# A change to a kernel

A Trainium2 kernel in Tile. Each change is traced through the code before it is run; then its result is given, and at the end why.

## The inputs

From the reference program:

~~~python
D_MODEL = 1024
BATCH = 1
SEQ = 1024
DEPTH = 1
PLE_DIM = 256
CONV_HEADS = 8
CONV_HEAD_DIM = 64
CONV_WIDTH = CONV_HEADS * CONV_HEAD_DIM
CONV_K = 3
MLA_HEADS = 8
Q_LORA = 256
KV_LORA = 128
QK_NOPE = 64
QK_ROPE = 32
V_HEAD = 64
MLA_WIDTH = MLA_HEADS * V_HEAD
D_MIX = CONV_WIDTH + MLA_WIDTH
D_IN = 3 * CONV_WIDTH + Q_LORA + KV_LORA + QK_ROPE
D_FF = 2816
FFN_CONV_K = 3
Q_BLOCK = 128
ROPE_THETA = 10000.0
EPS = 1e-6
kernel_name = "hybrid_shortconv_mla_convffn_ple"
_first_inputs = setup_inputs
_narrow_inputs = setup_inputs
~~~

The reference program's inputs, by name, type and shape:

~~~text
x: float32 [1, 1024, 1024]
p: float32 [1, 1, 1024, 256]
norm_mix_g: float32 [1, 1024]
w_in: float32 [1, 1024, 1952]
conv_w: float32 [1, 3, 512]
q_norm_g: float32 [1, 256]
w_uq: float32 [1, 256, 768]
kv_norm_g: float32 [1, 128]
w_ukv: float32 [1, 128, 1024]
w_o: float32 [1, 1024, 1024]
norm_ffn_g: float32 [1, 1024]
w_up: float32 [1, 1024, 5632]
ffn_conv_w: float32 [1, 3, 5632]
ffn_conv_b: float32 [1, 5632]
w_down: float32 [1, 2816, 1024]
ple_norm_g: float32 [1, 1024]
w_ple_gate: float32 [1, 1024, 1024]
w_ple_proj: float32 [1, 256, 1024]
final_norm_g: float32 [1024]
~~~

## The kernel

This version passes the check below. Lines that stand in the diff are not repeated here, as marked.

~~~python
from contextlib import ExitStack
import concourse.bass as bass
import concourse.tile as tile
from concourse import mybir
from concourse._compat import with_exitstack
F32 = mybir.dt.float32
FR = mybir.dt.float32r
AF = mybir.ActivationFunctionType
ALU = mybir.AluOpType
AX = mybir.AxisListType
P = 128
S = 1024
D = 1024
H = 8
NC_ = D // P
# ... lines 16 to 95 stand in the diff
        tt(out=s, in0=s, in1=v, op=ALU.mult)
        ts(out=s, in0=s, scalar1=-0.5, scalar2=1.5, op0=ALU.mult, op1=ALU.add)
# ... lines 98 to 116 stand in the diff
            act(out=t, in_=src, func=AF.Copy, scale=vc(w + 1))
        else:
            act(out=t, in_=src, func=AF.Identity, scale=vc(w + 1), bias=vc(bias))
# ... lines 120 to 247 stand in the diff
        mm(p, kvh[:, c], vwl, start=False, stop=False)
        mm(p, kvl[:, c], vwh, start=False, stop=True)
# ... lines 250 to 446 stand in the diff
    pos = np.arange(S, dtype=np.float32)
    inv = (np.float32(10000.0) ** (-np.arange(0, dim, 2, dtype=np.float32) / np.float32(dim))).astype(np.float32)
    ang = pos[None, :] * inv[:, None]
    cos, sin = np.cos(ang), np.sin(ang)
    c = np.zeros((P, S + P), np.float32)
    c[0:64, 0:S] = 1.0
    c[64:80, 0:S] = cos
    c[80:96, 0:S] = cos
    c[96:112, 0:S] = -sin
    c[112:128, 0:S] = sin
    c[:, S:] = np.eye(P, dtype=np.float32)
    return c
def kernel(**inputs):
    import numpy as np
    import concourse.bacc as bacc
    from concourse.bass_utils import run_bass_kernel_spmd
    a = {k: np.asarray(v) for k, v in inputs.items()}
    cat = np.concatenate
    def chunks(w):
        return w.reshape(-1, P, w.shape[1])
    def unit(w):
        return np.ascontiguousarray(chunks(w).transpose(1, 0, 2)).reshape(P, -1)
    def units_dk(w, per):
        k, n = w.shape[0] // P, w.shape[1] // P
        t = w.reshape(k, P, n // per, per, P).transpose(2, 1, 3, 0, 4)
        return [t[i].reshape(P, -1) for i in range(n // per)]
    w_in, w_o, w_up, w_dn = a["w_in"][0], a["w_o"][0], a["w_up"][0], a["w_down"][0]
    us = []
    for b in range(4):
        for o in (0, 1024, 512):
            us.append(unit(w_in[:, o + b * P:o + b * P + P]))
    us += units_dk(w_o[0:512], 2)
    us += units_dk(w_o[512:1024], 2)
# ... lines 480 to 488 stand in the diff
    us += units_dk(a["w_ple_proj"][0], 4)
    def swap(w):
        return cat([w[..., 16:32], w[..., 0:16]], -1)
    kr = w_in[:, 1920:1952]
    wlat = cat([w_in[:, 1536:1952], swap(kr)], 1).reshape(NC_, P, 448)
    uq = a["w_uq"][0].reshape(2, P, H, 96)
    uq = cat([uq, swap(uq[..., 64:96])], -1)
    uq = uq.reshape(2, P, 4, 256).transpose(2, 1, 0, 3).reshape(4, P, 512)
    ukv = a["w_ukv"][0].reshape(P, H, 2, 64).transpose(0, 2, 1, 3).reshape(P, 1024)
    def col(v):
        return v.reshape(-1, P).T
    def convw(w):
        n = w.shape[1] // P
        return w.reshape(3, n, P).transpose(2, 1, 0)
    fw = convw(a["ffn_conv_w"][0]).reshape(P, 2, NFF, 3).transpose(0, 2, 1, 3).reshape(P, -1)
    fb = col(a["ffn_conv_b"][0]).reshape(P, 2, NFF).transpose(0, 2, 1).reshape(P, -1)
    vecs = cat([col(a["norm_mix_g"][0]), col(a["norm_ffn_g"][0]), col(a["ple_norm_g"][0]),
                col(a["final_norm_g"]), col(a["q_norm_g"][0]), col(a["kv_norm_g"][0]),
                convw(a["conv_w"][0]).reshape(P, -1), fw, fb], 1)
    arrs = {
        "xT": a["x"][0].T.reshape(NC_, P, S),
# ... lines 510 to 515 stand in the diff
        "cst": _constants(),
    }
    nc = bacc.Bacc("TRN2", target_bir_lowering=False, num_devices=1, dynamic_dma_scratch_size=1024)
    arrays, args = {}, []
    for k, v in arrs.items():
        v = np.ascontiguousarray(v)
        assert v.dtype == np.float32
# ... lines 523 to 529 stand in the diff
    return np.ascontiguousarray(o.reshape(D, S).T).reshape(1, S, D)
~~~

## The check

Each version is built for the chip and then run in the instruction-level simulator with its race detector on. The run must end, and the outputs must be finite and agree with the reference within bounds. A version can fail by a data race, a semaphore race, a deadlock, NaN or inf, wrong values, a read of memory that it has not written, or a refusal by the build. The simulator fills memory that was never written with NaN and refuses most reads of bytes that still belong to an earlier tile. Tile gives a tile its slot at its first write; tiles of one tag take their slots in the order in which the code first writes them, while other ready work may be reordered; a deadlock over slots is found when the kernel is built.

## Change 1, to the kernel above

~~~diff
--- before.py
+++ after.py
@@ -16,80 +16,110 @@
 NFF = 22
 EPS = 1e-6
 SCALE = 96.0 ** -0.5
-GROUPS = [4, 4, 4, 4, 4, 2]
+GROUPS = [4, 4, 4, 4, 3, 3]
 V_MIX, V_FFN, V_PLE, V_FIN, V_Q, V_KV, V_CW, V_FW, V_FB = 0, 8, 16, 24, 32, 34, 35, 47, 179
 NV = 223
-U_CONV, U_OC, U_OM, U_UP, U_DN, U_GATE, U_PROJ, NU = 0, 12, 16, 20, 64, 86, 94, 96
+U_CONV, U_OC, U_OM, U_UP, U_GATE, U_PROJ = 0, 12, 16, 20, 64, 72
 @with_exitstack
-def tile_block(ctx, tc, xT, pT, wlat, wun, wuq, wukv, vecs, cst, out):
+def tile_block(ctx, tc, xT, pT, wlat, wun, wdn, wuq, wukv, vecs, cst, out):
     nc = tc.nc
     mm = nc.tensor.matmul
     act = nc.scalar.activation
     tt = nc.vector.tensor_tensor
+    ptt = nc.gpsimd.tensor_tensor
     stt = nc.vector.scalar_tensor_tensor
-    const = ctx.enter_context(tc.tile_pool(name="const", bufs=1, side="left"))
-    wp = ctx.enter_context(tc.tile_pool(name="wp", bufs=2, side="left"))
-    tmp = ctx.enter_context(tc.tile_pool(name="tmp", bufs=6, side="left"))
-    ps = ctx.enter_context(tc.tile_pool(name="ps", bufs=3, space=bass.MemoryType.PSUM))
-    dram = ctx.enter_context(tc.tile_pool(name="dram", bufs=1, space=bass.MemoryType.DRAM))
+    ctx.enter_context(tc.manual_schedule(engines={mybir.EngineType.PE}))
     def pool(name, side, bufs=1):
         st = ExitStack()
         p = st.enter_context(tc.tile_pool(name=name, bufs=bufs, side=side, reuse_waits="tile"))
         return p, st.close
-    def ft(nm="t"):
-        return tmp.tile([P, S], F32, name="tmp")
+    const, const_done = pool("const", "left")
+    wp, wp_done = pool("wp", "left", 2)
+    tmp, tmp_done = pool("tmp", "left", 4)
+    ps = ctx.enter_context(tc.tile_pool(name="ps", bufs=2, space=bass.MemoryType.PSUM))
+    dram = ctx.enter_context(tc.tile_pool(name="dram", bufs=1, space=bass.MemoryType.DRAM))
+    f = lambda t: t.bitcast(F32)
+    HALF = [slice(0, 512), slice(512, 1024)]
+    tpool = [tmp]
+    def ft(dt=F32, shape=None):
+        return tpool[0].tile(shape or [P, S], dt, name="tmp")
     def big():
         return ps.tile([P, S], F32, name="big")
     def small():
-        return ps.tile([P, 512], F32, name="small", bufs=2)
-    f = lambda t: t.bitcast(F32)
+        return ps.tile([P, 512], F32, name="small", bufs=4)
+    def halves(p):
+        return [p[:, s] for s in HALF]
+    def pieces(acc):
+        if isinstance(acc, list):
+            return [(acc[i], HALF[i]) for i in range(2)]
+        return [(acc, slice(0, S))]
+    clock = [0.0]
+    later = []
+    def defer(us, fn):
+        later.append((clock[0] + us, len(later), fn))
+    def tick(us):
+        clock[0] += us
+        while True:
+            due = [x for x in later if x[0] <= clock[0]]
+            if not due:
+                return
+            x = min(due)
+            later.remove(x)
+            x[2]()
+    def flush():
+        while later:
+            x = min(later)
+            later.remove(x)
+            x[2]()
     vec = const.tile([P, NV], F32, name="vec")
     nc.scalar.dma_start(out=vec, in_=vecs)
     ident = const.tile([P, P], F32, name="ident")
-    nc.scalar.dma_start(out=ident, in_=cst[:, S:S + P])
     ones = const.tile([P, 1], F32, name="ones")
     nc.vector.memset(ones, 1.0)
     onesr = const.tile([P, P], FR, name="onesr")
     nc.vector.memset(f(onesr), 1.0)
     def vc(i):
         return vec[:, i:i + 1]
+    def load_raw(src, n=1024, eng=None):
+        raw = wp.tile([P, n], F32, name="wraw", bufs=3)
+        (eng or nc.sync).dma_start(out=raw, in_=src)
+        return raw
     def load_unit(src, n=1024):
-        raw = wp.tile([P, n], F32, name="wraw", bufs=3)
-        nc.sync.dma_start(out=raw, in_=src)
+        raw = load_raw(src, n)
         wh = wp.tile([P, n], FR, name="whi")
         wl = wp.tile([P, n], FR, name="wlo")
         act(out=wh, in_=raw, func=AF.Copy)
-        nc.gpsimd.tensor_tensor(out=wl, in0=raw, in1=f(wh), op=ALU.subtract)
+        ptt(out=wl, in0=raw, in1=f(wh), op=ALU.subtract)
         return wh, wl
-    def gemm(p, wh, wl, xh, xl, first, last):
-        for h in range(2):
-            s = slice(h * 512, h * 512 + 512)
-            mm(p[:, s], wh, xh[:, s], start=first, stop=False)
-        for h in range(2):
-            s = slice(h * 512, h * 512 + 512)
-            mm(p[:, s], wh, xl[:, s], start=False, stop=False)
-        for h in range(2):
-            s = slice(h * 512, h * 512 + 512)
-            mm(p[:, s], wl, xh[:, s], start=False, stop=last)
-    def unit_gemm(u, xh, xl):
-        wh, wl = load_unit(wun[u])
-        p = big()
-        n = len(xh)
-        for k in range(n):
-            c = slice(k * P, k * P + P)
-            gemm(p, wh[:, c], wl[:, c], xh[k], xl[k], k == 0, k == n - 1)
-        return p
-    def rbc(ss, dim, name):
+    def gemm(acc, wh, wl, xh, xl, first, last, sl=HALF):
+        hv = acc if isinstance(acc, list) else halves(acc)
+        for p, s in zip(hv, sl):
+            mm(p, wh, xh[:, s], start=first, stop=False)
+        for p, s in zip(hv, sl):
+            mm(p, wh, xl[:, s], start=False, stop=False)
+        for p, s in zip(hv, sl):
+            mm(p, wl, xh[:, s], start=False, stop=last)
+        tick(0.648 * len(sl))
+    def blocks(acc, w, base, xh, xl, ks, n):
+        for k in ks:
+            c = slice((base + k) * P, (base + k) * P + P)
+            gemm(acc, w[0][:, c], w[1][:, c], xh[k], xl[k], k == 0, k == n - 1)
+    def unit_gemm(u, xh, xl, acc=None):
+        w = load_unit(wun[u])
+        acc = acc or big()
+        blocks(acc, w, 0, xh, xl, range(8), 8)
+        return acc
+    def rbc_a(ss, dim, n=8):
         p8 = small()
-        for t in range(8):
+        for t in range(n):
             mm(p8[:, t:t + 1], ss[:, t * P:t * P + P], ones, start=True, stop=True)
-        v = const.tile([P, 8], F32, name="rv", bufs=2)
-        s = const.tile([P, 8], F32, name="rs", bufs=2)
-        y = const.tile([P, 8], F32, name="ry", bufs=2)
-        yh = const.tile([P, 8], FR, name="ryh", bufs=2)
-        yl = const.tile([P, 8], F32, name="ryl", bufs=2)
+        v = const.tile([P, 8], F32, name="rv", bufs=2)[:, 0:n]
+        s = const.tile([P, 8], F32, name="rs", bufs=2)[:, 0:n]
+        y = const.tile([P, 8], F32, name="ry", bufs=2)[:, 0:n]
+        yh = const.tile([P, 8], FR, name="ryh", bufs=2)[:, 0:n]
+        yl = const.tile([P, 8], F32, name="ryl", bufs=2)[:, 0:n]
         ts = nc.vector.tensor_scalar
-        ts(out=v, in0=p8[:, 0:8], scalar1=1.0 / dim, scalar2=EPS, op0=ALU.mult, op1=ALU.add)
+        ts(out=v, in0=p8[:, 0:n], scalar1=1.0 / dim, scalar2=EPS, op0=ALU.mult, op1=ALU.add)
         act(out=s, in_=v, func=AF.Sqrt)
         nc.vector.reciprocal(out=y, in_=s)
         tt(out=s, in0=y, in1=y, op=ALU.mult)
@@ -98,19 +128,28 @@
         tt(out=y, in0=y, in1=s, op=ALU.mult)
         nc.vector.tensor_copy(out=yh, in_=y)
         tt(out=yl, in0=y, in1=f(yh), op=ALU.subtract)
-        dh = tmp.tile([P, 8, P], FR, name="tmp")
-        dl = tmp.tile([P, 8, P], FR, name="tmp")
-        idb = ident.unsqueeze(1).to_broadcast([P, 8, P])
-        tt(out=dh, in0=idb, in1=f(yh).unsqueeze(2).to_broadcast([P, 8, P]), op=ALU.mult)
-        nc.gpsimd.tensor_tensor(out=dl, in0=idb, in1=yl.unsqueeze(2).to_broadcast([P, 8, P]), op=ALU.mult)
-        pb = big()
-        for h in range(2):
-            mm(pb[:, h * 512:h * 512 + 512], onesr, dh[:, h * 4:h * 4 + 4, :], start=True, stop=False)
-        for h in range(2):
-            mm(pb[:, h * 512:h * 512 + 512], onesr, dl[:, h * 4:h * 4 + 4, :], start=False, stop=True)
-        r = const.tile([P, S], F32, name="rbc", bufs=2)
-        nc.scalar.copy(out=r, in_=pb)
+        dh = ft(FR, [P, 8, P])[:, 0:n]
+        dl = ft(FR, [P, 8, P])[:, 0:n]
+        idb = ident.unsqueeze(1).to_broadcast([P, n, P])
+        tt(out=dh, in0=idb, in1=f(yh).unsqueeze(2).to_broadcast([P, n, P]), op=ALU.mult)
+        tt(out=dl, in0=idb, in1=yl.unsqueeze(2).to_broadcast([P, n, P]), op=ALU.mult)
+        return dh, dl
+    def rbc_b(dh, dl, pl, n=8):
+        r = pl.tile([P, S], F32, name="rbc")[:, 0:n * P] if pl else None
+        for h in range(n // 4):
+            p = small()
+            c = slice(h * 4, h * 4 + 4)
+            mm(p, onesr, dh[:, c, :], start=True, stop=False)
+            mm(p, onesr, dl[:, c, :], start=False, stop=True)
+            if pl is None:
+                return p
+            nc.scalar.copy(out=r[:, HALF[h]], in_=p)
         return r
+    def rbc(ss, dim, pl, wait_a, wait_b, then, n=8):
+        def a():
+            dh, dl = rbc_a(ss, dim, n)
+            defer(wait_b, lambda: then(rbc_b(dh, dl, pl, n)))
+        defer(wait_a, a)
     def conv3(src, w, bias):
         t = ft()
         if bias is None:
@@ -120,128 +159,144 @@
         stt(out=t[:, 1:S], in0=src[:, 0:S - 1], scalar=vc(w), in1=t[:, 1:S], op0=ALU.mult, op1=ALU.add)
         stt(out=t[:, 0:S - 1], in0=src[:, 1:S], scalar=vc(w + 2), in1=t[:, 0:S - 1], op0=ALU.mult, op1=ALU.add)
         return t
-    def split(src, hi, lo):
+    def split(src, hi, lo, eng=None):
         nc.scalar.copy(out=hi, in_=src)
-        nc.gpsimd.tensor_tensor(out=lo, in0=src, in1=f(hi), op=ALU.subtract)
+        (eng or nc.gpsimd).tensor_tensor(out=lo, in0=src, in1=f(hi), op=ALU.subtract)
     def split_gain(x, g, hi, lo):
         act(out=hi, in_=x, func=AF.Copy, scale=g)
         stt(out=lo, in0=x, scalar=g, in1=f(hi), op0=ALU.mult, op1=ALU.subtract)
-    def square_acc(ss, x, first):
+    def square_acc(ss, x, first, eng=None):
         if first:
             act(out=ss, in_=x, func=AF.Square)
         else:
-            q = ft()
+            q = ft()[:, 0:x.shape[1]]
             act(out=q, in_=x, func=AF.Square)
-            nc.gpsimd.tensor_tensor(out=ss, in0=ss, in1=q, op=ALU.add)
+            (eng or nc.gpsimd).tensor_tensor(out=ss, in0=ss, in1=q, op=ALU.add)
+    def times(out_, acc, b):
+        for p, s in pieces(acc):
+            tt(out=out_[:, s], in0=p, in1=b[:, s], op=ALU.mult)
     latp, lat_done = pool("latp", "left")
-    ycp, yc_done = pool("ycp", "right")
     hp, h_done = pool("hp", "right")
     rawp, raw_done = pool("rawp", "right")
+    qh = [latp.tile([P, S], FR, name=f"qh{i}") for i in range(2)]
+    ql = [latp.tile([P, S], FR, name=f"ql{i}") for i in range(2)]
+    kvh = latp.tile([P, S], FR, name="kvh")
+    kvl = latp.tile([P, S], FR, name="kvl")
     T = latp.tile([P, S], F32, name="ropet")
-    nc.scalar.dma_start(out=T, in_=cst[:, 0:S])
+    kth = [latp.tile([P, S], FR, name=f"kth{i}") for i in range(3)]
+    ktl = [latp.tile([P, S], FR, name=f"ktl{i}") for i in range(3)]
     hh = [hp.tile([P, S], FR, name=f"hh{c}") for c in range(NC_)]
     hl = [hp.tile([P, S], FR, name=f"hl{c}") for c in range(NC_)]
     ss = rawp.tile([P, S], F32, name="ss")
     pq = [big(), big()]
-    pkv = big()
+    pkv = [small(), small()]
     pkr = [small(), small()]
     for c in range(NC_):
         x = ft()
         nc.sync.dma_start(out=x, in_=xT[c])
-        raw = wp.tile([P, 448], F32, name="wraw", bufs=3)
-        nc.scalar.dma_start(out=raw, in_=wlat[c])
+        raw = load_raw(wlat[c], 448, nc.scalar if c == 0 else nc.sync)
+        if c == 1:
+            nc.sync.dma_start(out=ident, in_=cst[:, S:S + P])
         wh = wp.tile([P, 512], FR, name="whi")
         wl = wp.tile([P, 384], FR, name="wlo")
         nc.vector.tensor_copy(out=wh[:, 0:384], in_=raw[:, 0:384])
         nc.vector.tensor_copy(out=wh[:, 448:512], in_=raw[:, 384:448])
+        split_gain(x, vc(V_MIX + c), hh[c], hl[c])
         tt(out=wl, in0=raw[:, 0:384], in1=f(wh)[:, 0:384], op=ALU.subtract)
         tt(out=wh[:, 384:448], in0=raw[:, 384:448], in1=f(wh)[:, 448:512], op=ALU.subtract)
-        split_gain(x, vc(V_MIX + c), hh[c], hl[c])
         square_acc(ss, x, c == 0)
         a, z = c == 0, c == NC_ - 1
         gemm(pq[0], wh[:, 0:128], wl[:, 0:128], hh[c], hl[c], a, z)
         gemm(pq[1], wh[:, 128:256], wl[:, 128:256], hh[c], hl[c], a, z)
         gemm(pkv, wh[:, 256:384], wl[:, 256:384], hh[c], hl[c], a, z)
         for h in range(2):
-            mm(pkr[h], wh[:, 384:512], hh[c][:, h * 512:h * 512 + 512], start=a, stop=False)
+            mm(pkr[h], wh[:, 384:512], hh[c][:, HALF[h]], start=a, stop=False)
         for h in range(2):
-            mm(pkr[h], wh[:, 384:512], hl[c][:, h * 512:h * 512 + 512], start=False, stop=z)
+            mm(pkr[h], wh[:, 384:512], hl[c][:, HALF[h]], start=False, stop=z)
+        tick(0.87)
+    nc.sync.dma_start(out=T, in_=cst[:, 0:S])
     rawq = [rawp.tile([P, S], F32, name=f"rawq{i}") for i in range(2)]
     rawkv = rawp.tile([P, S], F32, name="rawkv")
     rawkr = rawp.tile([P, S], F32, name="rawkr")
-    for i in range(2):
-        nc.scalar.copy(out=rawq[i], in_=pq[i])
-    nc.vector.tensor_copy(out=rawkv, in_=pkv)
+    nc.vector.tensor_copy(out=rawq[0], in_=pq[0])
+    nc.scalar.copy(out=rawq[1], in_=pq[1])
     krt = ft()
     for h in range(2):
-        s = slice(h * 512, h * 512 + 512)
+        s = HALF[h]
+        nc.scalar.copy(out=rawkv[:, s], in_=pkv[h])
         nc.scalar.copy(out=krt[64:128, s], in_=pkr[h][0:64])
         tt(out=rawkr[64:128, s], in0=pkr[h][64:128], in1=krt[64:128, s], op=ALU.add)
-    r1 = rbc(ss, D, "mix")
-    qh = [latp.tile([P, S], FR, name=f"qh{i}") for i in range(2)]
-    ql = [latp.tile([P, S], FR, name=f"ql{i}") for i in range(2)]
-    kvh = latp.tile([P, S], FR, name="kvh")
-    kvl = latp.tile([P, S], FR, name="kvl")
-    kth = [latp.tile([P, S], FR, name=f"kth{i}") for i in range(2)]
-    ktl = [latp.tile([P, S], FR, name=f"ktl{i}") for i in range(2)]
-    def lat_scale():
-        for t in rawq + [rawkv]:
-            nc.gpsimd.tensor_tensor(out=t, in0=t, in1=r1, op=ALU.mult)
-        tt(out=rawkr[64:128], in0=rawkr[64:128], in1=r1[64:128], op=ALU.mult)
+    def lat_norm(rows, dim, g, his, los):
+        ssx = ft()
+        for i, t in enumerate(rows):
+            square_acc(ssx, t, i == 0)
+        def then(r):
+            for i, t in enumerate(rows):
+                stt(out=t, in0=t, scalar=vc(g + i), in1=r, op0=ALU.mult, op1=ALU.mult)
+                split(t, his[i], los[i])
+        rbc(ssx, dim, rawp, 8.0, 8.0, then)
+    r1 = [None]
+    def lat_q():
+        for t in rawq:
+            ptt(out=t, in0=t, in1=r1[0], op=ALU.mult)
+        lat_norm(rawq, 256, V_Q, qh, ql)
+    def lat_kv():
+        ptt(out=rawkv, in0=rawkv, in1=r1[0], op=ALU.mult)
+        lat_norm([rawkv], 128, V_KV, [kvh], [kvl])
+    def lat_kr():
+        tt(out=rawkr[64:128], in0=rawkr[64:128], in1=r1[0][64:128], op=ALU.mult)
         tt(out=rawkr[64:128], in0=rawkr[64:128], in1=T[64:128], op=ALU.mult)
         sw = ft()
         nc.scalar.copy(out=sw[64:96], in_=rawkr[96:128])
         nc.scalar.copy(out=sw[96:128], in_=rawkr[64:96])
         tt(out=sw[64:128], in0=sw[64:128], in1=rawkr[64:128], op=ALU.add)
-        for i in range(2):
-            nc.scalar.copy(out=kth[i][64:128], in_=sw[64:128])
-            tt(out=ktl[i][64:128], in0=sw[64:128], in1=f(kth[i])[64:128], op=ALU.subtract)
-    def lat_norm(rows, dim, g, his, los):
-        ssx = ft()
-        for i, t in enumerate(rows):
-            square_acc(ssx, t, i == 0)
-        r = rbc(ssx, dim, "lat")
-        for i, t in enumerate(rows):
-            stt(out=t, in0=t, scalar=vc(g + i), in1=r, op0=ALU.mult, op1=ALU.mult)
-            split(t, his[i], los[i])
+        nc.scalar.copy(out=kth[0][64:128], in_=sw[64:128])
+        tt(out=ktl[0][64:128], in0=sw[64:128], in1=f(kth[0])[64:128], op=ALU.subtract)
+        for i in range(1, 3):
+            nc.vector.tensor_copy(out=kth[i][64:128], in_=f(kth[0])[64:128])
+            nc.vector.tensor_copy(out=ktl[i][64:128], in_=f(ktl[0])[64:128])
+    def set_r1(r):
+        r1[0] = r
+        defer(12, lat_q)
+        defer(36, lat_kr)
+        defer(44, lat_kv)
+    rbc(ss, D, hp, 4.0, 4.5, set_r1)
+    ycp, yc_done = pool("ycp", "left")
     yh, yl = [], []
     for b in range(4):
         pc = unit_gemm(U_CONV + 3 * b, hh, hl)
         t0 = ft()
-        tt(out=t0, in0=pc, in1=r1, op=ALU.mult)
+        times(t0, pc, r1[0])
         pg = unit_gemm(U_CONV + 3 * b + 1, hh, hl)
-        nc.gpsimd.tensor_tensor(out=t0, in0=t0, in1=r1, op=ALU.mult)
+        ptt(out=t0, in0=t0, in1=r1[0], op=ALU.mult)
         tt(out=t0, in0=pg, in1=t0, op=ALU.mult)
         t1 = conv3(t0, V_CW + 3 * b, None)
-        if b == 0:
-            lat_scale()
+        ptt(out=t1, in0=t1, in1=r1[0], op=ALU.mult)
         pb = unit_gemm(U_CONV + 3 * b + 2, hh, hl)
-        nc.gpsimd.tensor_tensor(out=t1, in0=t1, in1=r1, op=ALU.mult)
         tt(out=t1, in0=pb, in1=t1, op=ALU.mult)
         a = ycp.tile([P, S], FR, name=f"ych{b}")
         z = ycp.tile([P, S], FR, name=f"ycl{b}")
         split(t1, a, z)
         yh.append(a)
         yl.append(z)
-        if b == 0:
-            lat_norm(rawq, 256, V_Q, qh, ql)
-        if b == 1:
-            lat_norm([rawkv], 128, V_KV, [kvh], [kvl])
+    flush()
     raw_done()
     h_done()
-    atp, at_done = pool("atp", "left")
+    yp, y_done = pool("yp", "right")
+    atp, at_done = pool("atp", "right")
+    YH = [yp.tile([P, S], FR, name=f"ymh{i}") for i in range(4)]
+    YL = [yp.tile([P, S], FR, name=f"yml{i}") for i in range(4)]
     V = [atp.tile([P, H, P], FR, name=f"v{k}") for k in range(8)]
     kwh = atp.tile([P, 512], FR, name="kwh")
     kwl = atp.tile([P, 512], FR, name="kwl")
-    raw = wp.tile([P, 1024], F32, name="wraw", bufs=3)
-    nc.sync.dma_start(out=raw, in_=wukv)
+    raw = load_raw(wukv)
     vwh = wp.tile([P, 512], FR, name="whi")
     vwl = wp.tile([P, 512], FR, name="wlo")
+    nc.scalar.copy(out=vwh, in_=raw[:, 512:1024])
+    ptt(out=vwl, in0=raw[:, 512:1024], in1=f(vwh), op=ALU.subtract)
     nc.scalar.copy(out=kwh, in_=raw[:, 0:512])
-    nc.gpsimd.tensor_tensor(out=kwl, in0=raw[:, 0:512], in1=f(kwh), op=ALU.subtract)
-    nc.scalar.copy(out=vwh, in_=raw[:, 512:1024])
-    nc.gpsimd.tensor_tensor(out=vwl, in0=raw[:, 512:1024], in1=f(vwh), op=ALU.subtract)
-    for k in range(8):
+    ptt(out=kwl, in0=raw[:, 0:512], in1=f(kwh), op=ALU.subtract)
+    def v_chunk(k):
         c = slice(k * P, k * P + P)
         p = small()
         mm(p, kvh[:, c], vwh, start=True, stop=False)
@@ -250,197 +305,265 @@
         p3 = p.rearrange("p (h v) -> p h v", v=64)
         nc.scalar.copy(out=V[k][:, :, 0:64], in_=p3)
         tt(out=V[k][:, :, 64:128], in0=p3, in1=f(V[k])[:, :, 0:64], op=ALU.subtract)
-    x1d = dram.tile([NC_, P, S], F32, name="x1d")
-    for u in range(4):
-        wh, wl = load_unit(wun[U_OC + u])
-        for j in range(2):
-            d = 2 * u + j
-            x = ft()
-            nc.sync.dma_start(out=x, in_=xT[d])
-            p = big()
-            for k in range(4):
-                c = slice((j * 4 + k) * P, (j * 4 + k) * P + P)
-                gemm(p, wh[:, c], wl[:, c], yh[k], yl[k], k == 0, k == 3)
-            tt(out=x, in0=p, in1=x, op=ALU.add)
-            nc.scalar.dma_start(out=x1d[d], in_=x)
-    yc_done()
-    ymp, ym_done = pool("ymp", "right")
-    ptp, pt_done = pool("ptp", "right", 2)
-    qtp, qt_done = pool("qtp", "left", 2)
-    Y = [ymp.tile([P, S], F32, name=f"y{i}") for i in range(4)]
+        tick(0.65)
+    def k_pair(h):
+        p = big()
+        c = slice(h * 64, h * 64 + P)
+        gemm(p, kwh[:, c], kwl[:, c], kvh, kvl, True, True)
+        for i in range(2):
+            b = (h + i) % 3
+            src = p[i * 64:i * 64 + 64]
+            nc.scalar.copy(out=kth[b][0:64], in_=src)
+            tt(out=ktl[b][0:64], in0=src, in1=f(kth[b])[0:64], op=ALU.subtract)
     uq = [None]
-    def head_operands(h):
+    def q_head(h):
         if h % 2 == 0:
-            p = big()
-            c = slice(h * 64, h * 64 + P)
-            for n in range(2):
-                s = slice(n * 512, n * 512 + 512)
-                mm(p[:, s], kwh[:, c], kvh[:, s], start=True, stop=False)
-                mm(p[:, s], kwh[:, c], kvl[:, s], start=False, stop=False)
-                mm(p[:, s], kwl[:, c], kvh[:, s], start=False, stop=True)
-            for i in range(2):
-                nc.scalar.copy(out=kth[i][0:64], in_=p[i * 64:i * 64 + 64])
-                tt(out=ktl[i][0:64], in0=p[i * 64:i * 64 + 64], in1=f(kth[i])[0:64], op=ALU.subtract)
             uq[0] = load_unit(wuq[h // 2], 512)
+        p = big()
         wh, wl = uq[0]
-        p = big()
         for k in range(2):
             c = slice(k * 256 + (h % 2) * P, k * 256 + (h % 2) * P + P)
             gemm(p, wh[:, c], wl[:, c], qh[k], ql[k], k == 0, k == 1)
         q = ft()
-        a = qtp.tile([P, S], FR, name="qth")
-        z = qtp.tile([P, S], FR, name="qtl")
+        a = atp.tile([P, S], FR, name="qth", bufs=2)
+        z = atp.tile([P, S], FR, name="qtl", bufs=2)
         tt(out=q, in0=p, in1=T, op=ALU.mult)
         split(q, a, z)
         return a, z
-    for h in range(H):
-        qa, qz = head_operands(h)
-        ka, kz = kth[h % 2], ktl[h % 2]
-        for qq in range(4):
-            pth = ptp.tile([P, 8, 256], FR, name="pth")
-            ptl = ptp.tile([P, 8, 256], FR, name="ptl")
-            for j in range(2):
-                c = slice(qq * 256 + j * P, qq * 256 + j * P + P)
-                p = big()
-                for n in range(2):
-                    s = slice(n * 512, n * 512 + 512)
-                    mm(p[:, s], qa[:, c], ka[:, s], start=True, stop=False)
-                for n in range(2):
-                    s = slice(n * 512, n * 512 + 512)
-                    mm(p[:, s], qa[:, c], kz[:, s], start=False, stop=False)
-                for n in range(2):
-                    s = slice(n * 512, n * 512 + 512)
-                    mm(p[:, s], qz[:, c], ka[:, s], start=False, stop=True)
-                m = const.tile([P, 1], F32, name="mx", bufs=4)
-                su = const.tile([P, 1], F32, name="sm", bufs=4)
-                nc.vector.tensor_reduce(m, p, AX.X, ALU.max)
-                nc.vector.tensor_scalar(out=m, in0=m, scalar1=-SCALE, scalar2=None, op0=ALU.mult)
-                e = ft()
-                act(out=e, in_=p, func=AF.Exp, bias=m, scale=SCALE, accum_out=su)
-                nc.vector.reciprocal(out=su, in_=su)
-                nc.vector.tensor_scalar(out=e, in0=e, scalar1=su, scalar2=None, op0=ALU.mult)
-                t = big().rearrange("p (k q) -> p k q", q=P)
-                for k in range(8):
-                    nc.tensor.transpose(t[:, k, :], e[:, k * P:k * P + P], ident)
-                qs = slice(j * P, j * P + P)
-                nc.scalar.copy(out=pth[:, :, qs], in_=t)
-                tt(out=ptl[:, :, qs], in0=t, in1=f(pth)[:, :, qs], op=ALU.subtract)
-            o = small()[:, 0:256]
-            for k in range(8):
-                if k < 7:
-                    mm(o, V[k][:, h, :], pth[:, k, :], start=k == 0, stop=False)
-                mm(o[0:64], V[k][:, h, 0:64], ptl[:, k, :], start=False, stop=False)
-            mm(o, V[7][:, h, :], pth[:, 7, :], start=False, stop=True)
-            b = (h % 2) * 64
-            ys = Y[h // 2][b:b + 64, qq * 256:qq * 256 + 256]
-            nc.scalar.copy(out=ys, in_=o[64:128])
-            tt(out=ys, in0=o[0:64], in1=ys, op=ALU.add)
-    qt_done()
+    qT = {}
+    x1d = dram.tile([NC_, P, S], F32, name="x1d")
+    for k in range(4):
+        v_chunk(k)
+    for d in range(NC_):
+        if d % 2 == 0:
+            w = load_unit(wun[U_OC + d // 2])
+        x = ft()
+        nc.sync.dma_start(out=x, in_=xT[d])
+        p = big()
+        blocks(p, w, d % 2 * 4, yh, yl, range(4), 4)
+        tt(out=x, in0=p, in1=x, op=ALU.add)
+        nc.sync.dma_start(out=x1d[d], in_=x)
+        if d < 4:
+            v_chunk(4 + d)
+        if d == 4:
+            k_pair(0)
+        if d == 5:
+            qT[0] = q_head(0)
+    yc_done()
+    ptp, pt_done = pool("ptp", "left", 2)
+    E_ = {}
+    PT = {}
+    def scores(i):
+        h = i // 8
+        c = slice(i % 8 * P, i % 8 * P + P)
+        qa, qz = qT[h]
+        ka, kz = kth[h % 3], ktl[h % 3]
+        p = big()
+        for s in HALF:
+            mm(p[:, s], qa[:, c], ka[:, s], start=True, stop=False)
+        for s in HALF:
+            mm(p[:, s], qa[:, c], kz[:, s], start=False, stop=False)
+        for s in HALF:
+            mm(p[:, s], qz[:, c], ka[:, s], start=False, stop=True)
+        m = const.tile([P, 1], F32, name="mx", bufs=4)
+        su = const.tile([P, 1], F32, name="sm", bufs=4)
+        nc.vector.tensor_reduce(m, p, AX.X, ALU.max)
+        nc.vector.tensor_scalar(out=m, in0=m, scalar1=-SCALE, scalar2=None, op0=ALU.mult)
+        e = ft()
+        act(out=e, in_=p, func=AF.Exp, bias=m, scale=SCALE, accum_out=su)
+        nc.vector.reciprocal(out=su, in_=su)
+        if i % 8 in (0, 2, 3, 5, 6):
+            act(out=e, in_=e, func=AF.Copy, scale=su)
+        else:
+            nc.vector.tensor_scalar(out=e, in0=e, scalar1=su, scalar2=None, op0=ALU.mult)
+        E_[i] = e
+        tick(1.3)
+    def transposes(i):
+        if i % 2 == 0:
+            PT[i // 2] = (ptp.tile([P, 8, 256], FR, name="pth"), ptp.tile([P, 8, 256], FR, name="ptl"))
+        pth, ptl = PT[i // 2]
+        e = E_.pop(i)
+        qs = slice(i % 2 * P, i % 2 * P + P)
+        for g in range(2):
+            t = small().rearrange("p (k q) -> p k q", q=P)
+            for k in range(4):
+                nc.tensor.transpose(t[:, k, :], e[:, (g * 4 + k) * P:(g * 4 + k) * P + P], ident)
+            ks = slice(g * 4, g * 4 + 4)
+            nc.scalar.copy(out=pth[:, ks, qs], in_=t)
+            tt(out=ptl[:, ks, qs], in0=t, in1=f(pth)[:, ks, qs], op=ALU.subtract)
+        tick(0.87)
+    def values(j):
+        h = j // 4
+        pth, ptl = PT.pop(j)
+        o = small()[:, 0:256]
+        for k in range(8):
+            if k < 7:
+                mm(o, V[k][:, h, :], pth[:, k, :], start=k == 0, stop=False)
+            mm(o[0:64], V[k][:, h, 0:64], ptl[:, k, :], start=False, stop=False)
+        mm(o, V[7][:, h, :], pth[:, 7, :], start=False, stop=True)
+        b = slice(h % 2 * 64, h % 2 * 64 + 64)
+        c = slice(j % 4 * 256, j % 4 * 256 + 256)
+        y = yp.tile([P, 256], F32, name="yt", bufs=3)
+        nc.scalar.copy(out=y[b], in_=o[64:128])
+        tt(out=y[b], in0=o[0:64], in1=y[b], op=ALU.add)
+        nc.vector.tensor_copy(out=YH[h // 2][b, c], in_=y[b])
+        ptt(out=YL[h // 2][b, c], in0=y[b], in1=f(YH[h // 2])[b, c], op=ALU.subtract)
+        tick(1.75)
+    NT = 8 * H
+    scores(0)
+    for i in range(NT):
+        h = i // 8
+        if i + 1 < NT:
+            scores(i + 1)
+        transposes(i)
+        if i % 2 == 0 and i >= 2:
+            values(i // 2 - 1)
+        if i % 8 == 3 and h % 2 == 1 and h < H - 1:
+            k_pair(h + 1)
+        if i % 8 == 5 and h < H - 1:
+            qT[h + 1] = q_head(h + 1)
     at_done()
+    pt_done()
     lat_done()
-    pt_done()
     xp, x_done = pool("xp", "left")
-    yhp, yh_done = pool("yhp", "right")
     x1 = [xp.tile([P, S], F32, name=f"x{c}") for c in range(NC_)]
     for d in range(NC_):
         nc.sync.dma_start(out=x1[d], in_=x1d[d])
-    yh = [yhp.tile([P, S], FR, name=f"ymh{i}") for i in range(4)]
-    yl = [yhp.tile([P, S], FR, name=f"yml{i}") for i in range(4)]
-    for i in range(4):
-        split(Y[i], yh[i], yl[i])
+    accs = {}
+    ws = {}
+    def out_mla(d, ks):
+        if d % 2 == 0 and ks[0] == 0:
+            ws[d // 2] = load_unit(wun[U_OM + d // 2])
+        if d not in accs:
+            accs[d] = [small(), small()] if d == 2 else big()
+        blocks(accs[d], ws[d // 2], d % 2 * 4, YH, YL, ks, 4)
+    out_mla(0, [0, 1, 2])
+    out_mla(1, [0, 1, 2])
+    values(NT // 2 - 1)
+    out_mla(2, [0, 1, 2])
     ss = xp.tile([P, S], F32, name="ss")
     hh = [xp.tile([P, S], FR, name=f"hh{c}") for c in range(NC_)]
     hl = [xp.tile([P, S], FR, name=f"hl{c}") for c in range(NC_)]
-    for u in range(4):
-        wh, wl = load_unit(wun[U_OM + u])
-        for j in range(2):
-            d = 2 * u + j
-            p = big()
-            for k in range(4):
-                c = slice((j * 4 + k) * P, (j * 4 + k) * P + P)
-                gemm(p, wh[:, c], wl[:, c], yh[k], yl[k], k == 0, k == 3)
-            tt(out=x1[d], in0=p, in1=x1[d], op=ALU.add)
-            split_gain(x1[d], vc(V_FFN + d), hh[d], hl[d])
-            square_acc(ss, x1[d], d == 0)
-    yh_done()
-    ym_done()
+    for d in range(NC_):
+        out_mla(d, [3] if d < 3 else [0, 1, 2, 3])
+        for p, s in pieces(accs[d]):
+            tt(out=x1[d][:, s], in0=p, in1=x1[d][:, s], op=ALU.add)
+        split_gain(x1[d], vc(V_FFN + d), hh[d], hl[d])
+        square_acc(ss, x1[d], d == 0)
+    y_done()
     gp, g_done = pool("gp", "right", 6)
-    r2 = []
+    tmpb, tmpb_done = pool("tmpb", "right", 4)
+    tpools = [tmp, tmpb]
+    cnt = [0]
+    r2 = [None]
+    pend = []
+    def ff_evac(c, j, acc, ab):
+        a = ft()
+        times(a, acc, r2[0])
+        ab.append(conv3(a, V_FW + 3 * (2 * c + j), V_FB + 2 * c + j))
+        if j == 0:
+            act(out=ab[0], in_=ab[0], func=AF.Silu)
+        else:
+            g, u = ab
+            tt(out=g, in0=g, in1=u, op=ALU.mult)
+            a = gp.tile([P, S], FR, name="guh")
+            z = gp.tile([P, S], FR, name="gul")
+            split(g, a, z)
+            done[c] = (a, z)
     def ff_chunk(c):
         ab = []
+        tpool[0] = tmpb if c % 2 else tmp
         for j in range(2):
-            p = unit_gemm(U_UP + 2 * c + j, hh, hl)
-            if not r2:
-                r2.append(rbc(ss, D, "ffn"))
-            a = ft()
-            tt(out=a, in0=p, in1=r2[0], op=ALU.mult)
-            ab.append(conv3(a, V_FW + 3 * (2 * c + j), V_FB + 2 * c + j))
-        g, u = ab
-        act(out=g, in_=g, func=AF.Silu)
-        tt(out=g, in0=g, in1=u, op=ALU.mult)
-        a = gp.tile([P, S], FR, name="guh")
-        z = gp.tile([P, S], FR, name="gul")
-        split(g, a, z)
-        return a, z
+            acc = unit_gemm(U_UP + 2 * c + j, hh, hl, [small(), small()] if c == 1 and j == 0 else None)
+            if r2[0] is None:
+                pend.append((c, j, acc, ab))
+            else:
+                ff_evac(c, j, acc, ab)
+    def set_r2(r):
+        r2[0] = r
+        while pend:
+            ff_evac(*pend.pop(0))
     done = {}
+    rbc(ss, D, xp, 8.5, 5.0, set_r2)
     nxt = 0
-    un = U_DN
+    col = 0
     c0 = 0
-    for n in GROUPS:
-        while nxt < min(c0 + n + 1, NFF):
-            done[nxt] = ff_chunk(nxt)
+    for g, n in enumerate(GROUPS):
+        last = g == len(GROUPS) - 1
+        ahead = c0 + n + 1 if g < len(GROUPS) - 2 else NFF
+        while nxt < ahead:
+            ff_chunk(nxt)
             nxt += 1
-        per = 8 // n
-        for u in range(NC_ // per):
-            wh, wl = load_unit(wun[un])
-            un += 1
-            for j in range(per):
-                d = u * per + j
-                p = big()
-                for k in range(n):
-                    c = slice((j * n + k) * P, (j * n + k) * P + P)
-                    gemm(p, wh[:, c], wl[:, c], done[c0 + k][0], done[c0 + k][1], k == 0, k == n - 1)
-                tt(out=x1[d], in0=p, in1=x1[d], op=ALU.add)
+        for d in range(NC_):
+            if d % 2 == 0:
+                w = load_unit(wdn[:, col:col + 2 * n * P], 2 * n * P)
+                col += 2 * n * P
+            p = big()
+            blocks(p, w, d % 2 * n, [done[c0 + k][0] for k in range(n)], [done[c0 + k][1] for k in range(n)], range(n), n)
+            tt(out=x1[d], in0=p, in1=x1[d], op=ALU.add)
+            if last:
+                if d == 0:
+                    ss = xp.tile([P, S], F32, name="ss")
+                    hh, hl = [], []
+                hh.append(xp.tile([P, S], FR, name=f"hh{d}"))
+                hl.append(xp.tile([P, S], FR, name=f"hl{d}"))
+                split_gain(x1[d], vc(V_PLE + d), hh[d], hl[d])
+                square_acc(ss, x1[d], d == 0)
         c0 += n
-    g_done()
-    pp, p_done = pool("pp", "right")
-    ph = [pp.tile([P, S], FR, name=f"ph{i}") for i in range(2)]
-    pl = [pp.tile([P, S], FR, name=f"pl{i}") for i in range(2)]
+    ph = [gp.tile([P, S], FR, name="guh") for i in range(2)]
+    pl = [gp.tile([P, S], FR, name="gul") for i in range(2)]
     for i in range(2):
         t = ft()
         nc.sync.dma_start(out=t, in_=pT[i])
         split(t, ph[i], pl[i])
-    ss = xp.tile([P, S], F32, name="ss")
-    hh = [xp.tile([P, S], FR, name=f"hh{c}") for c in range(NC_)]
-    hl = [xp.tile([P, S], FR, name=f"hl{c}") for c in range(NC_)]
-    for d in range(NC_):
-        split_gain(x1[d], vc(V_PLE + d), hh[d], hl[d])
-        square_acc(ss, x1[d], d == 0)
-    r3 = None
-    sf = pp.tile([P, S], F32, name="sf")
-    for d in range(NC_):
-        p = unit_gemm(U_GATE + d, hh, hl)
-        if r3 is None:
-            r3 = rbc(ss, D, "ple")
-        if d % 4 == 0:
-            pwh, pwl = load_unit(wun[U_PROJ + d // 4])
-        g = ft()
-        tt(out=g, in0=p, in1=r3, op=ALU.mult)
+    r3 = [None]
+    gp_pend = []
+    sf = [xp.tile([P, 512], F32, name=f"sf{i}") for i in range(2)]
+    def gate_evac(h, d, p):
+        s = HALF[h]
+        g = ft()[:, 0:512]
+        tt(out=g, in0=p[:, HALF[0]], in1=r3[0][:, s], op=ALU.mult)
         act(out=g, in_=g, func=AF.Sigmoid)
-        p = big()
-        for k in range(2):
-            c = slice(((d % 4) * 2 + k) * P, ((d % 4) * 2 + k) * P + P)
-            gemm(p, pwh[:, c], pwl[:, c], ph[k], pl[k], k == 0, k == 1)
-        tt(out=g, in0=p, in1=g, op=ALU.mult)
-        tt(out=x1[d], in0=x1[d], in1=g, op=ALU.add)
-        square_acc(sf, x1[d], d == 0)
-    r4 = rbc(sf, D, "fin")
-    for d in range(NC_):
-        o = ft()
-        stt(out=o, in0=x1[d], scalar=vc(V_FIN + d), in1=r4, op0=ALU.mult, op1=ALU.mult)
-        nc.sync.dma_start(out=out[d], in_=o)
-    p_done()
+        tt(out=g, in0=p[:, HALF[1]], in1=g, op=ALU.mult)
+        tt(out=x1[d][:, s], in0=x1[d][:, s], in1=g, op=ALU.add)
+        square_acc(sf[h], x1[d][:, s], d == 0, nc.vector)
+    def set_r3(r):
+        r3[0] = r
+        while gp_pend:
+            gate_evac(*gp_pend.pop(0))
+    def final(h):
+        def run(r):
+            for d in range(NC_):
+                o = ft()[:, 0:512]
+                stt(out=o, in0=x1[d][:, HALF[h]], scalar=vc(V_FIN + d), in1=r, op0=ALU.mult, op1=ALU.mult)
+                nc.sync.dma_start(out=out[d][:, HALF[h]], in_=o)
+        return run
+    rbc(ss, D, xp, 8.0, 4.0, set_r3)
+    for h in range(2):
+        s = HALF[h]
+        for d in range(NC_):
+            w = load_unit(wun[U_GATE + d])
+            if d % 4 == 0:
+                wj = load_unit(wun[U_PROJ + d // 4])
+            p = big()
+            for k in range(2):
+                c = slice((d % 4 * 2 + k) * P, (d % 4 * 2 + k) * P + P)
+                gemm([p[:, HALF[1]]], wj[0][:, c], wj[1][:, c], ph[k], pl[k], k == 0, k == 1, [s])
+            for k in range(NC_):
+                c = slice(k * P, k * P + P)
+                gemm([p[:, HALF[0]]], w[0][:, c], w[1][:, c], hh[k], hl[k], k == 0, k == NC_ - 1, [s])
+            if r3[0] is None:
+                gp_pend.append((h, d, p))
+            else:
+                gate_evac(h, d, p)
+        rbc(sf[h], D, xp if h == 0 else None, 5.0, 5.0, final(h), 4)
+    flush()
+    tmpb_done()
+    g_done()
     x_done()
+    tmp_done()
+    wp_done()
+    const_done()
 def _constants():
     import numpy as np
     dim = 32
@@ -480,9 +603,10 @@
     for c in range(NFF):
         for o in (0, NFF * P):
             us.append(unit(w_up[:, o + c * P:o + c * P + P]))
+    dn = []
     c0 = 0
     for n in GROUPS:
-        us += units_dk(w_dn[c0 * P:(c0 + n) * P], 8 // n)
+        dn += units_dk(w_dn[c0 * P:(c0 + n) * P], 2)
         c0 += n
     for d in range(NC_):
         us.append(unit(a["w_ple_gate"][0][:, d * P:d * P + P]))
@@ -510,6 +634,7 @@
         "pT": a["p"][0, 0].T.reshape(2, P, S),
         "wlat": wlat,
         "wun": np.stack(us),
+        "wdn": cat(dn, 1),
         "wuq": uq,
         "wukv": ukv,
         "vecs": vecs,
@@ -523,7 +648,7 @@
         arrays[f"in_{k}_dram"] = v
         args.append(nc.dram_tensor(f"in_{k}_dram", v.shape, F32, kind="ExternalInput").ap())
     args.append(nc.dram_tensor("out_0_dram", (NC_, P, S), F32, kind="ExternalOutput").ap())
-    with tile.TileContext(nc) as tc:
+    with tile.TileContext(nc, schedule_with_timeline_sim=True) as tc:
         tile_block(tc, *args)
     r = run_bass_kernel_spmd(nc, [arrays], core_ids=[0])
     o = r.results[0]["out_0_dram"]
~~~

### Trace

1. Hunks in order.
- Constants: `GROUPS` ends 3, 3; new input `wdn`; `U_GATE` 64, `U_PROJ` 72.
- Pools: PE under `manual_schedule`; `tmp` 4 slots; `big` 2 slots, `small` 4; `defer`/`tick`/`flush` delay the emission of code; `ident` load moved.
- `gemm`, `blocks`, `unit_gemm` accept half lists; `rbc` splits into `rbc_a`/`rbc_b`, its result in tag `rbc` of a passed pool.
- Latent phase: `pkv` in two `small`; three `kth`/`ktl`; deferred `lat_q`, `lat_kr`, `lat_kv`.
- Attention: pipelined `scores`, `transposes`, `values`; pools `yp`, `atp`, `ptp`; `values(31)` after the pool closes.
- FFN: `tmpb`, `pend`, `wdn` slices, `gp` reused for `ph`/`pl`.
- Gate and final norm per half, `sf[h]`.
- Host: `dn`, `wdn`, a scheduling flag.

2. PSUM. `big` is 2 × 2 banks and `small` 4 × 1, 8 banks in all. The latent loop holds `pq` (2 big), `pkv` and `pkr` (4 small). All are copied out before the first `rbc_a` asks for a `small`.

3. SBUF in the conv phase. `wp` 28, `tmp` 16, `latp` 13 × 4 = 52, `ycp` 32, `hp` 68, `rawp` 24 KiB: 220 KiB = 225280 B. `const` with 32 B padding: 896 + 512 + 32 + 512 + 320 + 256 = 2528 B. The total 227808 B is under 229376 − 1024 = 228352 B. Attention needs 215 KiB and the FFN 216 KiB, each plus `const`.

4. Is `r1[0]` set before `times(t0, pc, r1[0])`? Each `gemm` ticks 1.296. `a` is due at 4.0 and fires at 5.18; `rbc_b` is due at 9.68 and fires at 10.37, the eighth `gemm` of `pc`. It is set in time. `ident` is loaded at `c == 1`, before `rbc_a` reads it.

5. `tmp` in the conv loop. `lat_q` fires at 23.3 with `t1`, `ssx`, `q` live; at 32.4 `ssx`, `dh`, `dl`; `lat_kr` with `t0`, `sw`; `lat_kv` at 54.4 with `t1`, `ssx`. The peak stays within 4. The second `rbc` tile of `rawp` (72.6) follows every read of the first (41.5).

6. `whi`/`wlo`, 2 slots. `vwh` lives to `v_chunk(7)` at d = 3; the unit of d = 0 dies after d = 1, so d = 2 finds a slot. `uq` of head 0 lives to `q_head(1)` while the unit of d = 4 dies after d = 5, freeing a slot for d = 6. `ws[0]` and `ws[1]` overlap; `ws[2]` loads at d = 4 once `ws[0]` is dead. No third live pair arises.

7. K rotation. `k_pair(0)` fills buffers 0, 1. At h = 1 `k_pair(2)` fills 2, 0 while head 1 reads 1. At h = 5 `k_pair(6)` fills 0, 1 while head 5 reads 2, with columns 384:512 of `kwh`. Rows 64:128 of all three come from `lat_kr`. Indices hold.

8. Operands. `ptt` touches SBUF only; the Trainium skill, "PSUM — Partial Sum Buffer", states that GpSimd cannot reach PSUM and that a VectorE instruction takes at most one PSUM tensor input. `times`, `gate_evac` and the final `stt` with `r` in PSUM each have one.

9. Does `values(NT // 2 - 1)` read dead tiles? The loop ends with `values(30)` at i = 62. `values(31)` reads `V` (`atp`) and `pth`, `ptl` (`ptp`) after `at_done()` and `pt_done()`. `xp` (108 KiB) covers `latp`, `ptp` and part of `atp`. If tiles lie in declaration order, `x1` (32 KiB) falls in the 52 KiB of `latp`, and `ss`, `hh`, `hl` are first written after `values(31)`. How the builder treats an access after a close is not printed. This stays a possible fault, not a shown one.

10. Output projection. `accs[0]`, `accs[1]` are big, `accs[2]` two small; `start` at k = 0, `stop` at k = 3; `YH[3]` is completed by `values(31)` before k = 3. The groups sit in separate banks.

11. FFN. `a` fires at 9.07, `rbc_b` at 14.26, inside c = 0, j = 1; `pend` holds only (0, 0). At g = 4 `ahead` is 22, so chunks 16 to 21 are live: 6 of 6 `guh` slots. `ph` takes slots of chunks 16 to 18. `units_dk(..., 2)` gives column block `j*n + k`, matching `d % 2 * n + k`. `us` has 12 + 4 + 4 + 44 = 64 units before the gate. All consistent.

12. Gate, h = 0. Each d ticks 10 × 0.648 = 6.48. `a` fires at 8.42 and `set_r3` at 12.96, the end of d = 1, with two `big` held. `r3[0]` is `pl.tile([P, S], F32, name="rbc")` in `xp`, and `pool("xp", "left")` has `bufs=1`: one slot. The earlier `r2` is dead by then.

13. Can the next `rbc` tile of `xp` get that slot? `rbc(sf[h], D, xp if h == 0 else None, 5.0, 5.0, final(h), 4)` passes `xp` at h = 0. `a` fires at 5.18 into h = 1, in d = 0; `rbc_b` is due at 10.18 and fires at 10.37, in d = 1. Its `nc.scalar.copy(out=r[:, HALF[h]], in_=p)` is the first write of a new `rbc` tile. The slot is held by `r3[0]`, which `tt(out=g, in0=p[:, HALF[0]], in1=r3[0][:, s], ...)` reads up to `gate_evac(1, 7)`. The copy must wait for that read.

14. Can those reads run first? `final(0)` is emitted at once and writes eight `o = ft()` tiles, each by an `stt` that reads `r`. `tpool[0]` is `tmpb` since c = 21, so `o` and the `g = ft()` of `gate_evac(1, 1)` to `(1, 7)` share one tag, and tiles of one tag are first written in code order. The chain: `o` of d = 0 waits on `r`; `r` waits on the release of `r3[0]`; the release waits on the first write of `g` in `gate_evac(1, 7)`; that write comes after all eight `o`. The cycle is closed on any schedule.

15. Remaining. At h = 1 the pool is `None`, `rbc_b` returns the `small` itself, and `flush()` emits the last stores. `sf[h]` is first written at d = 0 of each half.

16. Weighing. Step 9 comes earlier in the code but depends on unprinted builder behaviour; a refusal there would come first. Steps 13 and 14 give a slot cycle that follows from printed lines alone and is found when the kernel is built. The forecast is a deadlock over the single `rbc` slot of `xp`.

Verdict before the run: it deadlocks (chance of passing: 6 in 100).

### Result

The version deadlocked.

~~~text
DeadlockException: Deadlock detected!
Tile rbc_9517 (needed by I-9521, InstTensorCopy from kernel.py::146) is waiting for a slot of tag 'rbc' (without tag= or offset=, a tile's tag is its name) of pool 'xp' (bufs=1); all of that tag's slots are held by rbc_9121.
Tile big_9617 (needed by I-9618, InstMatmult from kernel.py::97) is waiting for a slot of tag 'big' (without tag= or offset=, a tile's tag is its name) of pool 'ps' (bufs=2); all of that tag's slots are held by big_9498, big_9572.
Tile whi_9658 (needed by I-9660, InstActivation from kernel.py::91) is waiting for a slot of tag 'whi' (without tag= or offset=, a tile's tag is its name) of pool 'wp' (bufs=2); all of that tag's slots are held by whi_9428, whi_9613.
Tile wraw_9752 (needed by I-9753, InstDMACopy from kernel.py::85) is waiting for a slot of tag 'wraw' (without tag= or offset=, a tile's tag is its name) of pool 'wp' (bufs=3); all of that tag's slots are held by wraw_9656, wraw_9662, wraw_9707.
If the tiles on a line above must be live at the same time, raise bufs= for their tag or give some of them another tag.
  line 651, in kernel: with tile.TileContext(nc, schedule_with_timeline_sim=True) as tc:
~~~

## Trying a fix

Steps 13 and 14 found it: rbc_9517, first written by the copy in rbc_b, waits for xp's single slot, held by rbc_9121, the tile in r3[0]. The big, whi and wraw lines queue behind it. The half-width result needs its own tag.

~~~diff
--- before.py
+++ after.py
@@ -136,5 +136,5 @@
         return dh, dl
     def rbc_b(dh, dl, pl, n=8):
-        r = pl.tile([P, S], F32, name="rbc")[:, 0:n * P] if pl else None
+        r = pl.tile([P, n * P], F32, name="rbc" if n == 8 else "rbf") if pl else None
         for h in range(n // 4):
             p = small()
~~~

final(0) now reads a tile that waits for nothing held by r3[0], so its eight stores and the later gate evacuations can proceed. Only xp gains a tag, of 2 KiB: the FFN phase rises from 216 to 218 KiB, with const 225760 B, under 228352 B. The conv phase is unchanged because hp and rawp use n = 8. The remaining risks are values(31) after the pool closes, and any numeric fault or race that the build failure hid. Chance of passing: 85 in 100.

The patched version passed the check.

The run confirms that the build finishes and that the outputs pass the check; the patched version was not run on a chip. The patch cures the fault: the half-width result no longer shares the slot that `r3[0]` occupies. It adds no wait between the two and gives up no part of the change, only 2 KiB per partition in `xp`. The pass does not confirm each space figure in the forecast.

## Why change 1 failed

One slot cannot hold two tiles that must be live at once. The rule that decides the case is the check's own: tiles of one tag are first written in code order. It puts the eight `o = ft()` of `final(0)` before the `g = ft()` of the later evacuations, whose reads alone let `r3[0]` go.

The original kernel gave `rbc` `bufs=2` and formed `r4` after the last read of `r3`.

On a chip. The build stops while the instructions are being ordered, so no program exists and nothing reaches a chip.

The trace in hindsight. Steps 13 and 14 decided the case and hold. The order of `o` before `g` in step 14 is not printed in the message; it follows from the check's rule and the code, and the wait on `big` fits it.

Step 9 left open how the builder treats an access after a close. The patched version keeps `values(NT // 2 - 1)` after `at_done()` and `pt_done()`, so the check accepts it there. The pass also bears out that the slots of steps 5, 6 and 11 suffice and that the pools of step 3 fit; it does not confirm each figure.

To carry over. When a change defers or interleaves phases so that a helper asks for a tile of a tag whose slots are all held, find the last read of each tile that holds one. If every slot's last read must wait, directly or through a chain, for the new tile's first write or for a reader of the new tile, the build deadlocks.
